# A change to a kernel

A Trainium2 kernel in raw Bass. Each change is traced through the code before it is run; then its result is given, and at the end why.

## The inputs

From the reference program:

~~~python
D_MODEL = 1024
BATCH = 1
SEQ = 1024
DEPTH = 1
DEC_BATCH = 1
DEC_SEQ = 32
PAST_LEN = 2048
CHUNK = 64
N_META = 16
QBLOCK = 128
SB_HEADS = 8
SB_DIM = 64
SB_WIDTH = SB_HEADS * SB_DIM
DF_HEADS = 4
DF_DIM = 64
DF_VDIM = 2 * DF_DIM
DF_QK = 2 * DF_HEADS * DF_DIM
DF_WIDTH = DF_HEADS * DF_VDIM
MIX_WIDTH = SB_WIDTH + DF_WIDTH
IN_COLS = 3 * SB_WIDTH + 2 * DF_QK + DF_WIDTH
ROPE_THETA = 500000.0
ROT_DIM = DF_DIM // 4
N_GROUPS = 4
EXPERTS_PER_GROUP = 8
N_EXPERTS = N_GROUPS * EXPERTS_PER_GROUP
TOP_K_IN_GROUP = 2
D_EXPERT = 256
EPS = 1e-6
kernel_name = 'hymba_stickbreak_diffattn_hmoe_stream_step'
_drawn_inputs = setup_inputs
def setup_inputs(seed: int = 0) -> dict:
    key = jax.random.key(seed)
    ks = jax.random.split(key, 24)
    f32 = jnp.float32
    nrm = lambda k, shape, s=1.0: (jax.random.normal(k, shape, f32) * s)
    return {
        'x_prompt': nrm(ks[0], (BATCH, SEQ, D_MODEL)),
        'x_sample': nrm(ks[1], (DEC_BATCH, DEC_SEQ, D_MODEL)),
        'cache_sb_k': nrm(ks[2], (DEPTH, DEC_BATCH, PAST_LEN, SB_HEADS, SB_DIM)),
        'cache_sb_v': nrm(ks[3], (DEPTH, DEC_BATCH, PAST_LEN, SB_HEADS, SB_DIM)),
        'cache_diff_k': nrm(ks[4], (DEPTH, DEC_BATCH, PAST_LEN, 2 * DF_HEADS, DF_DIM)),
        'cache_diff_v': nrm(ks[5], (DEPTH, DEC_BATCH, PAST_LEN, DF_HEADS, DF_VDIM)),
        'meta_tokens': nrm(ks[6], (N_META, D_MODEL)),
        'norm_mix_g': 1.0 + nrm(ks[7], (DEPTH, D_MODEL), 0.02),
        'w_in': nrm(ks[8], (DEPTH, D_MODEL, IN_COLS), D_MODEL ** -0.5),
        'lambda_q1': nrm(ks[9], (DEPTH, DF_DIM), 0.1),
        'lambda_k1': nrm(ks[10], (DEPTH, DF_DIM), 0.1),
        'lambda_q2': nrm(ks[11], (DEPTH, DF_DIM), 0.1),
        'lambda_k2': nrm(ks[12], (DEPTH, DF_DIM), 0.1),
        'subln_g': 1.0 + nrm(ks[13], (DEPTH, DF_VDIM), 0.02),
        'w_out': nrm(ks[14], (DEPTH, MIX_WIDTH, D_MODEL), MIX_WIDTH ** -0.5),
        'norm_ffn_g': 1.0 + nrm(ks[15], (DEPTH, D_MODEL), 0.02),
        'w_group': nrm(ks[16], (DEPTH, D_MODEL, N_GROUPS), D_MODEL ** -0.5),
        'b_group': nrm(ks[17], (DEPTH, N_GROUPS), 0.01),
        'w_router': nrm(ks[18], (DEPTH, D_MODEL, N_EXPERTS), D_MODEL ** -0.5),
        'b_router': nrm(ks[19], (DEPTH, N_EXPERTS), 0.01),
        'w_gate': nrm(ks[20], (DEPTH, N_EXPERTS, D_MODEL, D_EXPERT), D_MODEL ** -0.5),
        'w_up': nrm(ks[21], (DEPTH, N_EXPERTS, D_MODEL, D_EXPERT), D_MODEL ** -0.5),
        'w_down': nrm(ks[22], (DEPTH, N_EXPERTS, D_EXPERT, D_MODEL), D_EXPERT ** -0.5),
        'final_norm_g': 1.0 + nrm(ks[23], (D_MODEL,), 0.02),
    }
def setup_inputs(seed=0):
    import zlib
    import numpy as np
    out = dict(_drawn_inputs(seed))
    spreads = {}
    factors = {'lambda_q1': 3.285,
     'lambda_k1': 8.0,
     'subln_g': 3.434,
     'b_group': 12.538,
     'b_router': 11.386,
     'final_norm_g': 8.447,
     'cache_sb_k': 2.667,
     'lambda_k2': 3.675,
     'norm_ffn_g': 3.39}
    for name, (base, spread) in spreads.items():
        noise = np.random.default_rng([zlib.crc32(name.encode()), seed]).standard_normal(out[name].shape)
        drawn = base * np.exp(spread * noise) if base else spread * noise
        out[name] = __import__('jax').numpy.asarray(drawn.astype(out[name].dtype))
    for name, factor in factors.items():
        out[name] = (out[name] * factor).astype(out[name].dtype)
    return out
~~~

## The kernel

This version passes the check below. Parts that the changes do not touch are left out, as marked.

~~~python
from contextlib import ExitStack
import numpy as np
import concourse.bass as bass
from concourse import mybir
# ... lines 5 to 10 stand in the diff
ACT = mybir.ActivationFunctionType
AX_X = mybir.AxisListType.X
ds = bass.ds
D = 1024
KC = D // P
SEQ = 1024
META = 16
CHUNK = 64
NS = 32
PAST = 2048
NPR = META + SEQ
FULL = NPR // P
TAIL = NPR - FULL * P
NT = FULL + 1
LAST = NS + TAIL
NTOK = FULL * P + LAST
SBH, SBD = 8, 64
DFH, DFD, DFV = 4, 64, 128
HP = 4
# ... lines 30 to 36 left out
MAXT = NE + (2 * NTOK) // P
# ... lines 38 to 40 left out
def rows_of(t):
    return P if t < FULL else LAST
def shape_constants():
# ... lines 44 to 53 left out
    half = DFD // 8
# ... lines 55 to 79 left out
def build(nc, A):
    with ExitStack() as keep:
        g = {}
        def sb(stack, name, shape, dt=F32):
            return stack.enter_context(nc.sbuf_tensor(name, shape, dt))
        def sem(stack, name):
            return stack.enter_context(nc.semaphore(name))
        g["const"] = sb(keep, "const", [P, NCONST])
        for n, (a, w) in CONST.items():
            g[n] = g["const"][:, a:a + w]
        g["lam"] = sb(keep, "lam", [P, 8])
        g["mixd"] = nc.dram_tensor("mix_scratch", [NTOK, D], F32).ap()
        g["xn2d"] = nc.dram_tensor("normed_scratch", [NTOK, D], F32).ap()
        g["ysd"] = nc.dram_tensor("expert_rows", [2 * NTOK, D], F32).ap()
        g["stores"] = sem(keep, "stores")
        with ExitStack() as att:
# ... lines 96 to 102 stand in the diff
                    g[f"qs_{n}_{w}"] = sb(att, f"qs_{n}_{w}", [P, HP, P])
            with ExitStack() as qs:
                for n in ("sb", "df"):
# ... lines 106 to 111 stand in the diff
                stacked(nc, A, g, st, sb, sem)
        g["h"] = sb(keep, "h", [P, NT, D])
        g["gates"] = sb(keep, "gates", [P, NT, 2])
        g["slot_token"] = sb(keep, "slot_token", [P, MAPT], I32)
        g["slot_row"] = sb(keep, "slot_row", [P, MAPT], I32)
        g["tile_expert"] = sb(keep, "tile_expert", [1, MAPT], I32)
        g["n_tiles"] = sb(keep, "n_tiles", [1, 2], I32)
        g["logits"] = sb(keep, "logits", [P, NT, NG + NE])
        g["w_gu"] = sb(keep, "w_gu", [P, WRING * 2 * KC * DE])
        g["w_dn"] = sb(keep, "w_dn", [P, WRING * EC * D])
        for n in ("gate_in", "up_in", "down_in"):
            g[n] = sem(keep, n)
        with ExitStack() as st:
            mix_out(nc, A, g, st, sb, sem)
        with ExitStack() as st:
            route(nc, A, g, st, sb, sem)
        with ExitStack() as st:
            experts(nc, A, g, st, sb, sem)
        with ExitStack() as st:
# ... lines 131 to 171 stand in the diff
    xs_rows = A["x_sample"].rearrange("a s d -> (a s) d")
# ... lines 173 to 184 stand in the diff
            elif t < FULL:
                sp.dma_start(xt[t % 2][:, :], x_rows[P * t - META:P * t + P - META, :]).then_inc(x_in[t % 2], 16)
# ... lines 187 to 210 stand in the diff
        def square(t):
            m = rows_of(t)
            act.wait_ge(x_in[t % 2], 16 * x_loads(t))
            if t >= 1:
# ... lines 215 to 261 stand in the diff
            nc.gpsimd.tensor_scalar(ss[0:m, t:t + 1], ss[0:m, t:t + 1], 1.0 / D, EPS, ALU.mult, ALU.add) \
                .then_inc(pool_own, 1)
            if t == 0:
                pool.wait_ge(const_in, 16)
            pool.wait_ge(pool_own, t + 1)
            nc.gpsimd.tensor_tensor(rstd[0:m, t:t + 1], ss[0:m, t:t + 1], g["neg_half"][0:m, 0:1], ALU.pow) \
# ... lines 268 to 303 stand in the diff
        def then(ins):
            own[0] += 1
            ins.then_inc(dve_own, 1)
            dve.wait_ge(dve_own, own[0])
# ... lines 308 to 379 stand in the diff
        then(nc.vector.tensor_scalar(lam[:, 4:5], lam[:, 5:6], -LAM_INIT, None, ALU.add))
        then(nc.vector.tensor_scalar(lam[:, 7:8], g["first_map"], -1.0, 1.0, ALU.mult, ALU.add))
        then(nc.vector.scalar_tensor_tensor(lam[:, 6:7], lam[:, 7:8], lam[:, 4:5], g["first_map"],
                                            ALU.mult, ALU.add))
    @blk.tensor
    def _(pe):
        ident = g["ident"]
        def transpose_x(t):
# ... lines 388 to 432 stand in the diff
    return n_stores
def attend(nc, A, g, st, sb, sem):
    jobs = []
    for i in range(FULL):
        for r in range(4):
            jobs += [("S", i, 2 * r), ("S", i, 2 * r + 1), ("Da", i, r), ("Db", i, r)]
    NJ = len(jobs)
    NKP = NPR + 0
    def keys(j):
        kind, i, _ = jobs[j]
        return P * (i + 1) if kind == "S" else min(P * (i + 1) + META, NPR)
# ... lines 444 to 463 left out
    wgroup_of = {u: n for n, u in enumerate([u for u in uses if u[0] == "w"])}
    s_of = {j: n for n, j in enumerate([j for j in range(NJ) if jobs[j][0] == "S"])}
    d_of = {j: n for n, j in enumerate([j for j in range(NJ) if jobs[j][0] != "S"])}
    a_of = {j: n for n, j in enumerate([j for j in range(NJ) if jobs[j][0] == "Db"])}
    pv_of = {j: n for n, j in enumerate([j for j in range(NJ) if groups(j)])}
    def count_to(table, j):
        return sum(1 for x in table if x <= j)
# ... lines 471 to 474 left out
    mix = [sb(st, f"mix{i}", [P, D]) for i in range(2)]
    nm = sb(st, "nm", [P, 2, len(d_of)])
    Z = sb(st, "Z", [P, 2, len(d_of)])
    rZ = sb(st, "rZ", [P, len(d_of)])
    cf = sb(st, "cf", [P, len(a_of)])
    identb = sb(st, "identb", [P, P], BF16)
    maskb = {"S": sb(st, "sb_maskb", [P, P], BF16), "D": sb(st, "df_maskb", [P, P + META], BF16)}
    psZ = st.enter_context(nc.psum_tensor("psZ", [P, 3, 1024], F32))
# ... lines 483 to 488 stand in the diff
    T_full, T_kept, pv_done, o_kept = sem(st, "T_full"), sem(st, "T_kept"), sem(st, "pv_done"), sem(st, "o_kept")
    dve_own, mix_stored = sem(st, "att_dve_own"), [sem(st, f"mix_stored{i}") for i in range(2)]
# ... lines 491 to 496 stand in the diff
        for b in range(2):
            sp.wait_ge(mix_stored[b], 16 * (FULL // 2))
    @blk.tensor
    def _(pe):
        def scores(j):
            kind, i, h = jobs[j]
            grp = "sb" if kind == "S" else "df"
            half = h % 2 if kind == "S" else (kind == "Db") * 1
            pair = h // 2 if kind == "S" else h
            r = slice(64 * half, 64 * half + 64)
            mask = maskb[kind[0]]
# ... lines 508 to 512 left out
            for a in range(0, n, 512):
# ... lines 514 to 521 left out
                lo = max(a, m0)
                last = nc.tensor.matmul(dst, g["qT_" + grp][r, pair, m0:m0 + P], g["kT_" + grp][r, pair, a:b],
                                        start=True, stop=(lo >= b))
                if lo < b:
                    last = nc.tensor.matmul(dst[:, lo - a:b - a], identb[:, :], mask[:, lo - m0:b - m0],
# ... lines 527 to 532 left out
        def transposes(j, n):
            kind = jobs[j][0]
            u = use_of[("w", j, n)]
            if n == 0:
                if kind == "S":
# ... lines 538 to 542 left out
            for x, (a, m) in enumerate(groups(j)[n]):
                last = nc.tensor.transpose(psT[0:m, P * x:P * x + P], C[j % 4][:, a:a + m], g["ident"])
            last.then_inc(T_full, 1)
        def values(j, n):
            kind, i, h = jobs[j]
            grp, w = ("sb", SBD) if kind == "S" else ("df", DFV)
            gr = groups(j)
            pe.wait_ge(T_kept, use_of[("w", j, n)] + 1)
# ... lines 551 to 561 stand in the diff
            if gr:
                transposes(k, 0)
            if k + 3 < NJ:
                scores(k + 3)
            for n in range(1, len(gr)):
                transposes(k, n)
# ... lines 568 to 571 left out
    def _(act):
        def keep_T(use):
# ... lines 574 to 576 left out
            if what == "z":
                nc.scalar.activation(zx[:, j % 4, 0:spill(j)], psT[:, 0:spill(j)], ACT.Copy).then_inc(T_kept, 1)
# ... lines 579 to 617 left out
        def keep_o(j):
            kind, i, h = jobs[j]
# ... lines 620 to 648 left out
    def _(dve):
        own = [0]
        def then(ins):
            own[0] += 1
            ins.then_inc(dve_own, 1)
            dve.wait_ge(dve_own, own[0])
        def row_max(j):
            d, n = d_of[j], min(keys(j), 1024)
            dve.wait_ge(qk_full, j + 1)
            if not spill(j):
                nc.vector.reduce_max(nm[:, 0, d:d + 1], psZ[:, j % 3, 0:n], AX_X, negate=True).then_inc(max_ready, 1)
# ... lines 660 to 665 left out
        def stick(j):
# ... lines 667 to 673 left out
            nc.vector.tensor_tensor(c, z, c, ALU.subtract).then_inc(t_ready, 1)
        def mix_maps(j):
# ... lines 676 to 680 left out
            then(nc.vector.tensor_scalar(cf[:, a:a + 1], Z[:, 0, d - 1:d], rZ[:, d:d + 1], g["lam"][:, 4:5],
                                         ALU.mult, ALU.mult))
            nc.vector.scalar_tensor_tensor(C[j % 4][:, 0:n], C[j % 4][:, 0:n], cf[:, a:a + 1], C[(j - 1) % 4][:, 0:n],
                                           ALU.mult, ALU.add).then_inc(a_ready, 1)
        nc.vector.tensor_copy(identb[:, :], g["ident"])
        nc.vector.tensor_copy(maskb["S"][:, :], g["sb_mask"])
        nc.vector.tensor_copy(maskb["D"][:, :], g["df_mask"]).then_inc(masks_ready, 1)
# ... lines 688 to 695 left out
def stacked(nc, A, g, st, sb, sem):
# ... lines 697 to 703 left out
    def chunks(j):
        return [(a, min(a + 512, keys(j))) for a in range(0, keys(j), 512)]
# ... lines 706 to 747 left out
    psT = st.enter_context(nc.psum_tensor("psTs", [P, 2, 512], F32))
    psO = st.enter_context(nc.psum_tensor("psOs", [P, 2, 512], F32))
    k_in = [sem(st, f"k_in{i}") for i in range(2)]
    v_in = [sem(st, f"v_in{i}") for i in range(2)]
# ... lines 752 to 755 left out
    dve_own, mix_stored = sem(st, "s_own"), sem(st, "s_mix")
    blk = st.enter_context(nc.Block())
    @blk.sync
    def _(sp):
        cache_k = {"sb": A["cache_sb_k"], "df": A["cache_diff_k"]}
        cache_v = {"sb": A["cache_sb_v"], "df": A["cache_diff_v"]}
        def load_k(x):
            grp, n = x
# ... lines 764 to 767 left out
            src = cache_k[grp].rearrange("l b t h d -> (l b t) (h d)")[512 * n:512 * n + 512, :]
            sp.dma_start(Kc[m % 2][:, :, :], src.rearrange("(x p) f -> p x f", p=P)).then_inc(k_in[m % 2], 16)
        def load_v(x):
# ... lines 771 to 774 left out
            _, grp, gi = jobs[j]
            src = cache_v[grp].rearrange("l b t h d -> (l b t) (h d)")[512 * n:512 * n + 512, 256 * gi:256 * gi + 256]
            sp.dma_start(Vc[m % 2][:, :, :], src.rearrange("(x p) f -> p x f", p=P)).then_inc(v_in[m % 2], 16)
# ... lines 778 to 788 left out
        sp.dma_start(g["mixd"][FULL * P:NTOK, :], mix8[:, :]).then_inc(mix_stored, 16)
        sp.wait_ge(mix_stored, 16)
    @blk.tensor
    def _(pe):
        def scores(j):
            who, grp, gi = jobs[j]
            q = g[f"qs_{grp}_{who}"]
            for n, (a, b) in enumerate(chunks(j)):
# ... lines 797 to 800 left out
                if who == "samp" and n == 0:
                    pe.wait_ge(T_kept, use_of[("k", grp, NKT - 1)] + 1)
# ... lines 803 to 811 left out
                    last = nc.tensor.matmul(psZ[:, c % 3, 0:b - a], g["ident"], g["new_mask"][:, 0:b - a],
                                            start=False, stop=True)
# ... lines 814 to 838 left out
                    last = nc.tensor.transpose(psT[0:m, u % 2, P * x:P * x + P], C[:, a:a + m], g["ident"])
# ... lines 840 to 843 left out
        def values(j, n):
            who, grp, gi = jobs[j]
# ... lines 846 to 851 left out
            if (j, n) in vload_of:
                v = vload_of[(j, n)]
                pe.wait_ge(v_in[v % 2], 16 * (v // 2 + 1))
# ... lines 855 to 878 left out
    def _(act):
        def keep_z(j, n):
# ... lines 881 to 888 left out
            nc.scalar.activation(zs[j % 2][:, a:b], psZ[:, c % 3, 0:b - a], ACT.Copy).then_inc(z_kept, 1)
        def exp_ln(j):
            s, n = s_of[j], keys(j)
            act.wait_ge(z_kept, chunk_of[(j, len(chunks(j)) - 1)] + 1)
# ... lines 893 to 907 left out
        def keep_o(j):
            who, grp, gi = jobs[j]
# ... lines 910 to 940 left out
    def _(dve):
        own = [0]
        def then(ins):
            own[0] += 1
            ins.then_inc(dve_own, 1)
            dve.wait_ge(dve_own, own[0])
        def keep_keys(grp):
            for n in range(NKT):
                u = use_of[("k", grp, n)]
                dve.wait_ge(T_full, u + 1)
                if grp == "df" and n == 0:
                    dve.wait_ge(qk_full, chunk_of[(5, len(chunks(5)) - 1)] + 1)
                nc.vector.tensor_copy(kTc[:, :, P * n:P * n + P],
                                      psT[:, u % 2, :].rearrange("p (c k) -> p c k", c=HP)).then_inc(T_kept, 1)
        def keep_w(j, n):
# ... lines 956 to 963 left out
            ps = psT[:, u % 2, :].rearrange("p (x q) -> p x q", q=P)
# ... lines 965 to 971 left out
        def body(j):
            n, z = keys(j), zs[j % 2]
            if jobs[j][1] == "df":
                d = d_of[j]
                dve.wait_ge(z_kept, chunk_of[(j, len(chunks(j)) - 1)] + 1)
                nc.vector.reduce_max(nm[:, d:d + 1], z[:, 0:n], AX_X, negate=True).then_inc(max_ready, 1)
                dve.wait_ge(p_ready, d + 1)
                then(nc.vector.reciprocal(rZ[:, d:d + 1], Z[:, d:d + 1]))
                then(nc.vector.tensor_scalar(rZ[:, d:d + 1], rZ[:, d:d + 1], g["lam"][:, 6:7], None, ALU.mult))
                nc.vector.tensor_scalar(R[:, :], g["fold"], rZ[:, d:d + 1], None, ALU.mult).then_inc(r_ready, 1)
# ... lines 982 to 987 left out
            nc.vector.tensor_tensor(c, z[:, 0:n], c, ALU.subtract).then_inc(t_ready, 1)
# ... lines 989 to 997 left out
def mix_out(nc, A, g, st, sb, sem):
    mixt = [sb(st, f"mixt{i}", [P, D]) for i in range(2)]
    xt = [sb(st, f"xr{i}", [P, D]) for i in range(2)]
# ... lines 1001 to 1008 left out
    junk = sb(st, "junk2", [P, D], BF16)
# ... lines 1010 to 1013 left out
    psT = st.enter_context(nc.psum_tensor("psTm", [P, 2, 512], F32))
# ... lines 1015 to 1022 left out
    y_full, h_ready, h_sq, h_rs, xn_ready = (sem(st, n) for n in ("y_full", "h_ready", "h_sq", "h_rs", "xn2_ready"))
    r_full, r_kept = sem(st, "r_full"), sem(st, "r_kept")
    xn_stored = [sem(st, f"xn_stored{i}") for i in range(2)]
    dve_own, pool_own = sem(st, "m_own"), sem(st, "m_pool_own")
# ... lines 1027 to 1036 left out
        return sum(2 if s in (0, FULL) else 1 for s in range(t % 2, t + 1, 2))
    blk = st.enter_context(nc.Block())
    @blk.sync
    def _(sp):
# ... lines 1041 to 1045 left out
        def load_x(t):
            if t >= 2:
                sp.wait_ge(h_ready, t - 1)
            if t == 0:
                sp.dma_start(xt[0][0:META, :], A["meta_tokens"]).then_inc(x_in[0], 16)
                sp.dma_start(xt[0][META:P, :], x_rows[0:P - META, :]).then_inc(x_in[0], 16)
            elif t < FULL:
                sp.dma_start(xt[t % 2][:, :], x_rows[P * t - META:P * t + P - META, :]).then_inc(x_in[t % 2], 16)
            else:
                sp.dma_start(xt[t % 2][0:NS, :], xs_rows).then_inc(x_in[t % 2], 16)
                sp.dma_start(xt[t % 2][NS:LAST, :], x_rows[SEQ - TAIL:SEQ, :]).then_inc(x_in[t % 2], 16)
# ... lines 1057 to 1067 left out
        sp.dma_start(gffn[:, :], A["norm_ffn_g"].broadcast_to([P, D])).then_inc(small_in, 16)
        sp.dma_start(wr[:, :, 0:NG], A["w_group"][0].rearrange("(p c) n -> p c n", c=KC)).then_inc(small_in, 16)
        sp.dma_start(wr[:, :, NG:], A["w_router"][0].rearrange("(p c) n -> p c n", c=KC)).then_inc(small_in, 16)
# ... lines 1071 to 1074 left out
        for e in range(WRING):
# ... lines 1076 to 1079 left out
            sp.dma_start(gu[:, e, 0], A["w_gate"][0, e].rearrange("(p c) f -> p c f", c=KC)).then_inc(g["gate_in"], 16)
            sp.dma_start(gu[:, e, 1], A["w_up"][0, e].rearrange("(p c) f -> p c f", c=KC)).then_inc(g["up_in"], 16)
# ... lines 1082 to 1088 left out
    def _(pool):
        own = [0]
        def then(ins):
            own[0] += 1
            ins.then_inc(pool_own, 1)
            pool.wait_ge(pool_own, own[0])
# ... lines 1095 to 1105 left out
        def store(t):
            m = rows_of(t)
            pool.wait_ge(xn_ready, t + 1)
# ... lines 1109 to 1119 left out
    def _(act):
# ... lines 1121 to 1127 left out
        def keep_T(use):
# ... lines 1129 to 1132 left out
            nc.scalar.activation(dst[:, 0:4, 0:m], psT[:, 0, 0:4 * m].rearrange("p (c m) -> p c m", c=4),
                                 ACT.Copy).then_inc(T_act, 1)
        def square(t):
            m = rows_of(t)
            act.wait_ge(h_ready, t + 1)
            if t >= 1:
                act.wait_ge(h_sq, t)
            nc.scalar.activation(junk[0:m, :], g["h"][0:m, t, :], ACT.Square,
                                 accum_out=ss[0:m, t, 4:5]).then_inc(h_sq, 1)
# ... lines 1142 to 1156 left out
    def _(dve):
        own = [0]
        def then(ins):
            own[0] += 1
            ins.then_inc(dve_own, 1)
            dve.wait_ge(dve_own, own[0])
# ... lines 1163 to 1182 left out
        def normalise(t):
            m = rows_of(t)
            dve.wait_ge(h_rs, t + 1)
            if t >= 2:
                dve.wait_ge(xn_stored[t % 2], 16 * (t // 2))
                dve.wait_ge(T_full, use_of[("x", t - 2)] + 1)
            swap = "p (f c) -> p c f"
            if t == 0:
                dve.wait_ge(small_in, 80)
            nc.vector.scalar_tensor_tensor(xn2[t % 2][0:m, :].rearrange("p (c f) -> p c f", c=KC),
                                           g["h"][0:m, t, :].rearrange(swap, c=KC), rs[0:m, t, 4:5],
                                           gffn[0:m, :].rearrange(swap, c=KC), ALU.mult, ALU.mult) \
                .then_inc(xn_ready, 1)
# ... lines 1196 to 1223 left out
    def _(pe):
        def transpose(use):
# ... lines 1226 to 1230 left out
            else:
                pe.wait_ge(xn_ready, t + 1)
# ... lines 1233 to 1235 left out
            src = (mixt if use[0] == "m" else xn2)[t % 2]
# ... lines 1237 to 1280 left out
def route(nc, A, g, st, sb, sem):
# ... lines 1282 to 1321 left out
    pairs_ready, counts_full, one_hot_ready, map_full = (sem(st, n) for n in ("pairs", "counts", "one_hot", "map_full"))
    dve_own = sem(st, "r_own")
    blk = st.enter_context(nc.Block())
    @blk.vector
    def _(dve):
        own = [0]
        def then(ins):
            own[0] += 1
            ins.then_inc(dve_own, 1)
            dve.wait_ge(dve_own, own[0])
# ... lines 1332 to 1344 left out
        V.tensor_tensor(ge[:, :, :], GL, gm[:, :, 0:1].to_broadcast([P, NT, NG]), ALU.subtract).then_inc(g_sub, 1)
# ... lines 1346 to 1358 left out
        V.tensor_tensor(dd[:, :], em[:, :, 1], em[:, :, 0], ALU.subtract).then_inc(d_sub, 1)
# ... lines 1360 to 1413 left out
        for n in range(2 * NT):
            V.tensor_scalar(in_row[:, n, :], g["iota"], row_f[:, n:n + 1], g["pair"][:, n:n + 1],
                            ALU.is_equal, ALU.mult).then_inc(one_hot_ready, 1)
# ... lines 1417 to 1430 left out
    def _(act):
# ... lines 1432 to 1436 left out
    def _(pe):
        pe.wait_ge(pairs_ready, 1)
        flat = Ms[:, :, :].rearrange("p t e -> p (t e)")
        nc.tensor.matmul(psA[:, 0:NT * NE], g["before"], flat, start=True, stop=True)
# ... lines 1441 to 1446 left out
def experts(nc, A, g, st, sb, sem):
# ... lines 1448 to 1457 left out
    psX = st.enter_context(nc.psum_tensor("psXe", [P, 2, 512], F32))
# ... lines 1459 to 1463 left out
    xT_full, xT_act, xT_dve = sem(st, "e_xT_full"), sem(st, "e_xT_act"), sem(st, "e_xT_dve")
# ... lines 1465 to 1467 left out
    dve_own, turn = sem(st, "e_own"), sem(st, "turn")
# ... lines 1469 to 1479 left out
    def _(sp):
# ... lines 1481 to 1490 left out
    def _(pool):
# ... lines 1492 to 1531 left out
    def _(pe):
        def transpose_x(t):
            pe.wait_ge(x_in, (t + 1) * 16)
            if not isinstance(t, int) or t >= 1:
                pe.wait_ge(xT_act, t)
                pe.wait_ge(xT_dve, t)
            for c in range(KC):
                last = nc.tensor.transpose(psX[:, c // 4, P * (c % 4):P * (c % 4) + P], xg[:, P * c:P * c + P],
                                           g["ident"])
            last.then_inc(xT_full, 1)
# ... lines 1542 to 1555 left out
                last = nc.tensor.transpose(psH[:, P * c:P * c + P], h[:, P * c:P * c + P], g["ident"])
# ... lines 1557 to 1581 left out
        last = last_tile(pe)
# ... lines 1583 to 1585 left out
    def _(act):
        def keep_xT(t):
            act.wait_ge(xT_full, t + 1)
            nc.scalar.activation(xgT[:, 0:4, :], psX[:, 0, :].rearrange("p (c m) -> p c m", c=4),
                                 ACT.Copy).then_inc(xT_act, 1)
# ... lines 1591 to 1612 left out
    def _(dve):
        def keep_xT(t):
            dve.wait_ge(xT_full, t + 1)
            nc.vector.tensor_copy(xgT[:, 4:8, :], psX[:, 1, :].rearrange("p (c m) -> p c m", c=4)).then_inc(xT_dve, 1)
# ... lines 1617 to 1641 left out
def combine(nc, A, g, st, sb, sem, n_stores):
# ... lines 1643 to 1647 left out
    junk = sb(st, "junk3", [P, D], BF16)
# ... lines 1649 to 1661 left out
    def _(sp):
# ... lines 1663 to 1671 left out
    def _(pool):
# ... lines 1673 to 1700 left out
    def _(dve):
# ... lines 1702 to 1723 left out
    def _(act):
# ... lines 1725 to 1739 left out
def kernel(**inputs):
# ... lines 1741 to 1744 left out
    for name in INS:
        a = np.ascontiguousarray(inputs[name])
        arrays[f"in_{name}"] = a
        aps[name] = nc.dram_tensor(f"in_{name}", a.shape, mybir.dt.from_np(a.dtype), kind="ExternalInput").ap()
    const = np.concatenate(list(shape_constants().values()), axis=1)
    arrays["in_const"] = const
    aps["const"] = nc.dram_tensor("in_const", const.shape, F32, kind="ExternalInput").ap()
    for name, shape in OUTS:
        aps[name] = nc.dram_tensor(f"out_{name}", shape, F32, kind="ExternalOutput").ap()
# ... lines 1754 to 1756 left out
~~~

## The check

Each version is built for the chip and then run in the instruction-level simulator with its race detector on. The run must end, and the outputs must be finite and agree with the reference within bounds. A version can fail by a data race, a semaphore race, a deadlock, NaN or inf, wrong values, a read of memory that it has not written, or a refusal by the build. The simulator fills memory that was never written with NaN and refuses most reads of bytes that still belong to an earlier tile.

## Change 1, to the kernel above

~~~diff
--- before.py
+++ after.py
@@ -5,6 +5,7 @@
 P = 128
 F32 = mybir.dt.float32
 BF16 = mybir.dt.bfloat16
+F32R = mybir.dt.float32r
 I32 = mybir.dt.int32
 U32 = mybir.dt.uint32
 ALU = mybir.AluOpType
@@ -96,7 +97,6 @@
             for n in ("sb", "df"):
                 g["kT_" + n] = sb(att, "kT_" + n, [P, HP, NPR])
                 g["kTnew_" + n] = sb(att, "kTnew_" + n, [P, HP, NS])
-                g["v_" + n] = sb(att, "v_" + n, [P, FULL, 512])
                 g["vtail_" + n] = sb(att, "vtail_" + n, [P, 512])
                 g["vnew_" + n] = sb(att, "vnew_" + n, [P, 512])
                 for w in ("tail", "samp"):
@@ -106,6 +106,8 @@
                     g["qT_" + n] = sb(qs, "qT_" + n, [P, HP, FULL * P])
                 with ExitStack() as st:
                     n_stores = project(nc, A, g, st, sb, sem)
+                for n in ("sb", "df"):
+                    g["v_" + n] = att.enter_context(nc.sbuf_tensor("v_" + n, [P, FULL, 512], F32, side="right"))
                 with ExitStack() as st:
                     attend(nc, A, g, st, sb, sem)
             with ExitStack() as st:
@@ -131,41 +133,55 @@
             combine(nc, A, g, st, sb, sem, n_stores)
 def project(nc, A, g, st, sb, sem):
     KINDS = [("sb", "q"), ("sb", "k"), ("sb", "v"), ("df", "q"), ("df", "k"), ("df", "v")]
-    units = [(cb, t) for cb in range(6) for t in range(NT)]
-    qk_units = [u for u, (cb, t) in enumerate(units) if KINDS[cb][1] != "v"]
+    BW = 256
+    NB = 6 * 512 // BW
+    def kind_of(b):
+        return KINDS[b // 2]
+    units = [(0, 0)]
+    for t in range(1, NT):
+        units += [(0, t), (1, t - 1)]
+    units += [(1, NT - 1)] + [(b, t) for b in range(2, NB) for t in range(NT)]
+    last_unit = {b: u for u, (b, t) in enumerate(units)}
+    first_unit = {b: u for u, (b, t) in reversed(list(enumerate(units)))}
+    split_at = {(0 if b == 1 else last_unit[b - 2]): b for b in range(1, NB)}
+    qk_units = [u for u, (b, t) in enumerate(units) if kind_of(b)[1] != "v"]
     qk_of = {u: n for n, u in enumerate(qk_units)}
-    rope_of = {u: n for n, u in enumerate([u for u in qk_units if KINDS[units[u][0]][0] == "df"])}
-    NAT = 2
-    def stores_of_slot(u):
-        n, count = qk_of[u], 0
-        for m in range(n % NAT, n, NAT):
-            cb, t = units[qk_units[m]]
-            if KINDS[cb][1] == "k":
-                count += 2 if t == FULL else 1
-        return count
+    rope_of = {u: n for n, u in enumerate([u for u in qk_units if kind_of(units[u][0])[0] == "df"])}
+    NAT = 4
+    def uses_nat(u):
+        return u in qk_of or units[u][1] < FULL
+    def nat_stores(u):
+        b, t = units[u]
+        if kind_of(b)[1] == "q" or not uses_nat(u):
+            return 0
+        return 2 if t == FULL else 1
     xt = [sb(st, f"x{i}", [P, D]) for i in range(2)]
-    xn = sb(st, "xn", [P, D])
     gmix = sb(st, "gmix", [P, D])
-    junk = sb(st, "junk", [P, D], BF16)
-    xnT = sb(st, "xnT", [P, KC, NTOK])
-    w = [sb(st, f"w{i}", [P, KC, 512]) for i in range(2)]
-    nat = [sb(st, f"nat{i}", [P, 512]) for i in range(NAT)]
-    rot = sb(st, "rot", [P, 2, 8, 16])
+    xh = sb(st, "xn_hi", [P, KC, NTOK], F32R)
+    xl = sb(st, "xn_lo", [P, KC, NTOK], F32R)
+    w = sb(st, "w", [P, KC // 2, BW])
+    wh = [st.enter_context(nc.sbuf_tensor(f"w_hi{i}", [P, KC, BW], F32R, side="right")) for i in range(2)]
+    wl = [st.enter_context(nc.sbuf_tensor(f"w_lo{i}", [P, KC, BW], F32R, side="right")) for i in range(2)]
+    nat = [sb(st, f"nat{i}", [P, BW]) for i in range(NAT)]
+    rot = sb(st, "rot", [P, 2, 4, 16])
     ss = sb(st, "ss", [P, NT])
     rstd = sb(st, "rstd", [P, NT])
     lamv = sb(st, "lamv", [P, 4, DFD])
     psX = st.enter_context(nc.psum_tensor("psX", [P, 2, 512], F32))
-    psP = st.enter_context(nc.psum_tensor("psP", [P, 4, 512], F32))
+    NPS = 4
+    psP = st.enter_context(nc.psum_tensor("psP", [P, NPS, 512], F32))
+    junk = g["qT_df"][:, 0, :]
     psQ = st.enter_context(nc.psum_tensor("psQ", [P, 2, 512], F32))
     const_in, gmix_in, lam_in = sem(st, "const_in"), sem(st, "gmix_in"), sem(st, "lam_in")
     x_in = [sem(st, f"x_in{i}") for i in range(2)]
-    w_in = [sem(st, f"w_in{i}") for i in range(2)]
+    w_in = sem(st, "w_in")
+    w_hi_ready, w_lo_ready = sem(st, "w_hi_ready"), sem(st, "w_lo_ready")
     squared, rstd_ready, xn_ready = sem(st, "squared"), sem(st, "rstd_ready"), sem(st, "xn_ready")
-    xT_full, xT_kept_act, xT_kept_dve = sem(st, "xT_full"), sem(st, "xT_kept_act"), sem(st, "xT_kept_dve")
+    xT_full, xh_ready, xl_ready = sem(st, "xT_full"), sem(st, "xh_ready"), sem(st, "xl_ready")
     proj_full, proj_kept = sem(st, "proj_full"), sem(st, "proj_kept")
     rope_done, qT_full, qT_kept = sem(st, "rope_done"), sem(st, "qT_full"), sem(st, "qT_kept")
     nat_stored = [sem(st, f"nat_stored{i}") for i in range(NAT)]
-    dve_own, pool_own = sem(st, "dve_own"), sem(st, "pool_own")
+    dve_own, pool_own, qs_zeroed = sem(st, "dve_own"), sem(st, "pool_own"), sem(st, "qs_zeroed")
     lam_sum, lam_exp = sem(st, "lam_sum"), sem(st, "lam_exp")
     n_stores = [0]
     x_rows = A["x_prompt"].rearrange("a s d -> (a s) d")
@@ -173,12 +189,14 @@
     w_dram = A["w_in"][0].rearrange("(c p) n -> p c n", p=P)
     def x_loads(t):
         return sum(2 if s in (0, FULL) else 1 for s in range(t % 2, t + 1, 2))
+    def chunks(half):
+        return slice(KC // 2 * half, KC // 2 * (half + 1))
     blk = st.enter_context(nc.Block())
     @blk.sync
     def _(sp):
         def load_x(t):
             if t >= 2:
-                sp.wait_ge(xn_ready, t - 1)
+                sp.wait_ge(xT_full, t - 1)
             if t == 0:
                 sp.dma_start(xt[0][0:META, :], A["meta_tokens"]).then_inc(x_in[0], 16)
                 sp.dma_start(xt[0][META:P, :], x_rows[0:P - META, :]).then_inc(x_in[0], 16)
@@ -187,24 +205,24 @@
             else:
                 sp.dma_start(xt[t % 2][0:NS, :], xs_rows).then_inc(x_in[t % 2], 16)
                 sp.dma_start(xt[t % 2][NS:LAST, :], x_rows[SEQ - TAIL:SEQ, :]).then_inc(x_in[t % 2], 16)
-        def load_w(cb):
-            if cb >= 2:
-                sp.wait_ge(proj_full, NT * (cb - 1))
-            for c in (0, KC // 2):
-                sp.dma_start(w[cb % 2][:, c:c + KC // 2, :],
-                             w_dram[:, c:c + KC // 2, 512 * cb:512 * cb + 512]).then_inc(w_in[cb % 2], 16)
+        def load_w(b):
+            for half in range(2):
+                if 2 * b + half:
+                    sp.wait_ge(w_lo_ready, 2 * b + half)
+                sp.dma_start(w[:, :, :], w_dram[:, chunks(half), BW * b:BW * b + BW]).then_inc(w_in, 16)
         load_x(0)
+        sp.dma_start(g["const"][:, :], A["const"]).then_inc(const_in, 16)
         sp.dma_start(gmix[:, :], A["norm_mix_g"].broadcast_to([P, D])).then_inc(gmix_in, 16)
-        sp.dma_start(g["const"][:, :], A["const"]).then_inc(const_in, 16)
+        load_w(0)
         load_x(1)
-        load_w(0)
+        load_x(2)
+        load_w(1)
         for n, name in enumerate(("lambda_q1", "lambda_k1", "lambda_q2", "lambda_k2")):
             sp.dma_start(lamv[:, n, :], A[name].broadcast_to([P, DFD])).then_inc(lam_in, 16)
-        for t in range(2, NT):
+        for t in range(3, NT):
             load_x(t)
-        load_w(1)
-        for cb in range(2, 6):
-            load_w(cb)
+        for b in range(2, NB):
+            load_w(b)
     @blk.scalar
     def _(act):
         nc.scalar.preload_act_table_set("natural_log_exp_and_others")
@@ -215,47 +233,57 @@
                 act.wait_ge(squared, t)
             nc.scalar.activation(junk[0:m, :], xt[t % 2][0:m, :], ACT.Square,
                                  accum_out=ss[0:m, t:t + 1]).then_inc(squared, 1)
+        def split_w(b):
+            for half in range(2):
+                act.wait_ge(w_in, 16 * (2 * b + half + 1))
+                nc.scalar.activation(wh[b % 2][:, chunks(half), :], w[:, :, :],
+                                     ACT.Copy).then_inc(w_hi_ready, 1)
         def keep_xT(t):
             m = rows_of(t)
             act.wait_ge(xT_full, t + 1)
-            nc.scalar.activation(xnT[:, 0:4, P * t:P * t + m],
-                                 psX[:, 0, 0:4 * m].rearrange("p (c m) -> p c m", c=4),
-                                 ACT.Copy).then_inc(xT_kept_act, 1)
+            for n in range(2):
+                nc.scalar.activation(xh[:, chunks(n), P * t:P * t + m],
+                                     psX[:, n, 0:4 * m].rearrange("p (c m) -> p c m", c=4),
+                                     ACT.Copy).then_inc(xh_ready, 1)
         def keep_proj(u):
-            cb, t = units[u]
-            group, kind = KINDS[cb]
+            b, t = units[u]
+            group, kind = kind_of(b)
             m = rows_of(t)
             act.wait_ge(proj_full, u + 1)
-            ps = psP[:, u % 4, :]
-            if kind == "v":
-                if t < FULL:
-                    nc.scalar.activation(g["v_" + group][:, t, :], ps, ACT.Copy).then_inc(proj_kept, 1)
-                else:
-                    nc.scalar.activation(g["vtail_" + group][0:TAIL, :], ps[NS:LAST, :], ACT.Copy)
-                    nc.scalar.activation(g["vnew_" + group][0:NS, :], ps[0:NS, :], ACT.Copy).then_inc(proj_kept, 1)
+            ps = psP[:, u % NPS, 0:BW]
+            if not uses_nat(u):
+                cols = slice(BW * (b % 2), BW * (b % 2) + BW)
+                nc.scalar.activation(g["vtail_" + group][0:TAIL, cols], ps[NS:LAST, :], ACT.Copy)
+                nc.scalar.activation(g["vnew_" + group][0:NS, cols], ps[0:NS, :], ACT.Copy).then_inc(proj_kept, 1)
                 return
-            n = qk_of[u]
-            if n >= NAT:
-                act.wait_ge(qT_full, n - NAT + 1)
-                if stores_of_slot(u):
-                    act.wait_ge(nat_stored[n % NAT], 16 * stores_of_slot(u))
-            nc.scalar.activation(nat[n % NAT][0:m, :], ps[0:m, :], ACT.Copy,
+            before = [s for s in range(u % NAT, u, NAT) if uses_nat(s)]
+            if before and before[-1] in qk_of:
+                act.wait_ge(qT_full, qk_of[before[-1]] + 1)
+            if sum(map(nat_stores, before)):
+                act.wait_ge(nat_stored[u % NAT], 16 * sum(map(nat_stores, before)))
+            nc.scalar.activation(nat[u % NAT][0:m, :], ps[0:m, :], ACT.Copy,
                                  scale=QSCALE if kind == "q" else 1.0).then_inc(proj_kept, 1)
         square(0)
+        split_w(0)
         square(1)
         keep_xT(0)
-        for u in range(len(units)):
-            if u < NT:
-                if u + 1 < NT:
-                    keep_xT(u + 1)
-                if u + 2 < NT:
-                    square(u + 2)
+        for u, (b, t) in enumerate(units):
+            if b == 0:
+                if t + 1 < NT:
+                    keep_xT(t + 1)
+                if t + 2 < NT:
+                    square(t + 2)
             keep_proj(u)
-            if u == NT:
+            if u in split_at:
+                split_w(split_at[u])
+            if u == first_unit[2]:
                 act.wait_ge(lam_sum, 1)
                 nc.scalar.activation(g["lam"][:, 2:4], g["lam"][:, 0:2], ACT.Exp).then_inc(lam_exp, 1)
     @blk.gpsimd
     def _(pool):
+        for group in ("sb", "df"):
+            for who in ("samp", "tail"):
+                nc.gpsimd.memset(g[f"qs_{group}_{who}"][:, :, :], 0.0).then_inc(qs_zeroed, 1)
         for t in range(NT):
             m = rows_of(t)
             pool.wait_ge(squared, t + 1)
@@ -268,36 +296,30 @@
                 .then_inc(rstd_ready, 1)
         k_out = {"sb": ("sb_k_prompt", "sb_k_sample"), "df": ("diff_k_prompt", "diff_k_sample")}
         v_out = {"sb": ("sb_v_prompt", "sb_v_sample"), "df": ("diff_v_prompt", "diff_v_sample")}
-        for u, (cb, t) in enumerate(units):
-            group, kind = KINDS[cb]
+        for u, (b, t) in enumerate(units):
+            group, kind = kind_of(b)
             if kind == "q":
                 continue
             names = (k_out if kind == "k" else v_out)[group]
-            prompt, samp = (A[n].rearrange("l b t h d -> (l b t) (h d)") for n in names)
-            if kind == "k" and group == "df":
+            cols = slice(BW * (b % 2), BW * (b % 2) + BW)
+            prompt, samp = (A[n].rearrange("l b t h d -> (l b t) (h d)")[:, cols] for n in names)
+            if u in rope_of:
                 pool.wait_ge(rope_done, rope_of[u] + 1)
             else:
                 pool.wait_ge(proj_kept, u + 1)
-            if kind == "v":
-                done = g["stores"]
-                if t < FULL:
-                    pool.dma_start(prompt[P * t:P * t + P, :], g["v_" + group][:, t, :]).then_inc(done, 16)
-                    n_stores[0] += 1
-                else:
-                    pool.dma_start(samp, g["vnew_" + group][0:NS, :]).then_inc(done, 16)
-                    pool.dma_start(prompt[FULL * P:NPR, :], g["vtail_" + group][0:TAIL, :]).then_inc(done, 16)
-                    n_stores[0] += 2
+            if not uses_nat(u):
+                pool.dma_start(samp, g["vnew_" + group][0:NS, cols]).then_inc(g["stores"], 16)
+                pool.dma_start(prompt[FULL * P:NPR, :], g["vtail_" + group][0:TAIL, cols]).then_inc(g["stores"], 16)
+                n_stores[0] += 2
+                continue
+            src, done = nat[u % NAT], nat_stored[u % NAT]
+            if t < FULL:
+                pool.dma_start(prompt[P * t:P * t + P, :], src[:, :]).then_inc(done, 16)
             else:
-                n = qk_of[u] % NAT
-                if t < FULL:
-                    pool.dma_start(prompt[P * t:P * t + P, :], nat[n][:, :]).then_inc(nat_stored[n], 16)
-                else:
-                    pool.dma_start(samp, nat[n][0:NS, :]).then_inc(nat_stored[n], 16)
-                    pool.dma_start(prompt[FULL * P:NPR, :], nat[n][NS:LAST, :]).then_inc(nat_stored[n], 16)
+                pool.dma_start(samp, src[0:NS, :]).then_inc(done, 16)
+                pool.dma_start(prompt[FULL * P:NPR, :], src[NS:LAST, :]).then_inc(done, 16)
         for n in range(NAT):
-            total = sum((2 if units[u][1] == FULL else 1) for u in qk_units
-                        if qk_of[u] % NAT == n and KINDS[units[u][0]][1] == "k")
-            pool.wait_ge(nat_stored[n], 16 * total)
+            pool.wait_ge(nat_stored[n], 16 * sum(nat_stores(u) for u in range(n, len(units), NAT)))
     @blk.vector
     def _(dve):
         own = [0]
@@ -308,72 +330,84 @@
         def normalise(t):
             m = rows_of(t)
             dve.wait_ge(rstd_ready, t + 1)
-            if t >= 1:
-                dve.wait_ge(xT_full, t)
-            nc.vector.scalar_tensor_tensor(xn[0:m, :], xt[t % 2][0:m, :], rstd[0:m, t:t + 1], gmix[0:m, :],
+            nc.vector.scalar_tensor_tensor(xt[t % 2][0:m, :], xt[t % 2][0:m, :], rstd[0:m, t:t + 1], gmix[0:m, :],
                                            ALU.mult, ALU.mult).then_inc(xn_ready, 1)
+        def split_w(b):
+            for half in range(2):
+                dve.wait_ge(w_hi_ready, 2 * b + half + 1)
+                nc.vector.tensor_tensor(wl[b % 2][:, chunks(half), :], w[:, :, :],
+                                        wh[b % 2][:, chunks(half), :].bitcast(F32), ALU.subtract) \
+                    .then_inc(w_lo_ready, 1)
         def keep_xT(t):
             m = rows_of(t)
-            dve.wait_ge(xT_full, t + 1)
-            nc.vector.tensor_copy(xnT[:, 4:8, P * t:P * t + m],
-                                  psX[:, 1, 0:4 * m].rearrange("p (c m) -> p c m", c=4)).then_inc(xT_kept_dve, 1)
+            for n in range(2):
+                dve.wait_ge(xh_ready, 2 * t + n + 1)
+                nc.vector.tensor_tensor(xl[:, chunks(n), P * t:P * t + m],
+                                        psX[:, n, 0:4 * m].rearrange("p (c m) -> p c m", c=4),
+                                        xh[:, chunks(n), P * t:P * t + m].bitcast(F32), ALU.subtract) \
+                    .then_inc(xl_ready, 1)
         def rope(u):
-            cb, t = units[u]
+            b, t = units[u]
             m = rows_of(t)
             dve.wait_ge(proj_kept, u + 1)
-            v = nat[qk_of[u] % NAT][0:m, :].rearrange("p (h d) -> p h d", h=8)
+            v = nat[u % NAT][0:m, :].rearrange("p (h d) -> p h d", h=4)
             x = v[:, :, 0:16]
             if rope_of[u] >= 1:
                 dve.wait_ge(rope_done, rope_of[u])
-            cos = g["cos"][0:m, 16 * t:16 * t + 16].unsqueeze(1).to_broadcast([m, 8, 16])
-            sin = g["sin"][0:m, 16 * t:16 * t + 16].unsqueeze(1).to_broadcast([m, 8, 16])
+            cos = g["cos"][0:m, 16 * t:16 * t + 16].unsqueeze(1).to_broadcast([m, 4, 16])
+            sin = g["sin"][0:m, 16 * t:16 * t + 16].unsqueeze(1).to_broadcast([m, 4, 16])
             nc.vector.tensor_tensor(rot[0:m, 0], x, cos, ALU.mult)
             then(nc.vector.tensor_tensor(rot[0:m, 1], x, sin, ALU.mult))
             nc.vector.tensor_tensor(v[:, :, 0:8], rot[0:m, 0, :, 0:8], rot[0:m, 1, :, 8:16], ALU.subtract)
             nc.vector.tensor_tensor(v[:, :, 8:16], rot[0:m, 0, :, 8:16], rot[0:m, 1, :, 0:8],
                                     ALU.add).then_inc(rope_done, 1)
         def keep_qT(u):
-            cb, t = units[u]
-            group, kind = KINDS[cb]
+            b, t = units[u]
+            group, kind = kind_of(b)
             n = qk_of[u]
             m = rows_of(t)
             dve.wait_ge(qT_full, n + 1)
-            ps = psQ[:, n % 2, 0:4 * m].rearrange("p (c m) -> p c m", c=4)
+            ps = psQ[:, n % 2, 0:2 * m].rearrange("p (c m) -> p c m", c=2)
+            pairs = slice(2 * (b % 2), 2 * (b % 2) + 2)
             if t < FULL:
-                last = nc.vector.tensor_copy(g[f"{kind}T_{group}"][:, :, P * t:P * t + P], ps)
+                last = nc.vector.tensor_copy(g[f"{kind}T_{group}"][:, pairs, P * t:P * t + P], ps)
             elif kind == "k":
-                nc.vector.tensor_copy(g["kT_" + group][:, :, FULL * P:NPR], ps[:, :, NS:LAST])
-                last = nc.vector.tensor_copy(g["kTnew_" + group][:, :, :], ps[:, :, 0:NS])
+                nc.vector.tensor_copy(g["kT_" + group][:, pairs, FULL * P:NPR], ps[:, :, NS:LAST])
+                last = nc.vector.tensor_copy(g["kTnew_" + group][:, pairs, :], ps[:, :, 0:NS])
             else:
-                for who, a, b in (("samp", 0, NS), ("tail", NS, LAST)):
-                    for p in range(HP):
+                dve.wait_ge(qs_zeroed, 4)
+                for who, lo, hi in (("samp", 0, NS), ("tail", NS, LAST)):
+                    for i in range(2):
+                        p = 2 * (b % 2) + i
                         for half in range(2):
                             c = 32 * (2 * (p % 2) + half)
                             r = slice(64 * half, 64 * half + 64)
-                            last = nc.vector.tensor_copy(g[f"qs_{group}_{who}"][r, p, c:c + b - a], ps[r, p, a:b])
+                            last = nc.vector.tensor_copy(g[f"qs_{group}_{who}"][r, p, c:c + hi - lo], ps[r, i, lo:hi])
             last.then_inc(qT_kept, 1)
-        for group in ("sb", "df"):
-            for who in ("samp", "tail"):
-                then(nc.vector.memset(g[f"qs_{group}_{who}"][:, :, :], 0.0))
         dve.wait_ge(gmix_in, 16)
         normalise(0)
+        split_w(0)
         keep_xT(0)
         normalise(1)
-        dve.wait_ge(lam_in, 64)
-        for n in range(2):
-            then(nc.vector.tensor_tensor(lamv[:, 2 * n, :], lamv[:, 2 * n, :], lamv[:, 2 * n + 1, :], ALU.mult))
-            red = nc.vector.reduce_sum(g["lam"][:, n:n + 1], lamv[:, 2 * n, :], AX_X)
-        red.then_inc(lam_sum, 1)
-        for u, (cb, t) in enumerate(units):
-            if u < NT:
-                if u + 1 < NT:
-                    keep_xT(u + 1)
-                if u + 2 < NT:
-                    normalise(u + 2)
+        for u, (b, t) in enumerate(units):
+            if b == 0:
+                if t + 1 < NT:
+                    keep_xT(t + 1)
+                if t + 2 < NT:
+                    normalise(t + 2)
             if u in rope_of:
                 rope(u)
             if u >= 1 and u - 1 in qk_of:
                 keep_qT(u - 1)
+            if u in split_at:
+                split_w(split_at[u])
+            if u == first_unit[2]:
+                dve.wait_ge(lam_in, 64)
+                for n in range(2):
+                    then(nc.vector.tensor_tensor(lamv[:, 2 * n, :], lamv[:, 2 * n, :], lamv[:, 2 * n + 1, :],
+                                                 ALU.mult))
+                    red = nc.vector.reduce_sum(g["lam"][:, n:n + 1], lamv[:, 2 * n, :], AX_X)
+                red.then_inc(lam_sum, 1)
         dve.wait_ge(lam_exp, 1)
         lam = g["lam"]
         then(nc.vector.tensor_tensor(lam[:, 5:6], lam[:, 3:4], lam[:, 2:3], ALU.subtract))
@@ -388,45 +422,45 @@
             m = rows_of(t)
             pe.wait_ge(xn_ready, t + 1)
             if t >= 1:
-                pe.wait_ge(xT_kept_act, t)
-                pe.wait_ge(xT_kept_dve, t)
+                pe.wait_ge(xl_ready, 2 * t)
             for c in range(KC):
                 last = nc.tensor.transpose(psX[:, c // 4, (c % 4) * m:(c % 4) * m + m],
-                                           xn[0:m, P * c:P * c + P], ident[0:m, 0:m])
+                                           xt[t % 2][0:m, P * c:P * c + P], ident[0:m, 0:m])
             last.then_inc(xT_full, 1)
         def products(u):
-            cb, t = units[u]
-            m = rows_of(t)
-            if t == 0:
-                pe.wait_ge(w_in[cb % 2], 32 * (cb // 2 + 1))
-            if cb == 0:
-                pe.wait_ge(xT_kept_act, t + 1)
-                pe.wait_ge(xT_kept_dve, t + 1)
-            if u >= 4:
-                pe.wait_ge(proj_kept, u - 3)
+            b, t = units[u]
+            m = rows_of(t)
+            if b == 0:
+                pe.wait_ge(xl_ready, 2 * (t + 1))
+            if u >= NPS:
+                pe.wait_ge(proj_kept, u - NPS + 1)
             for c in range(KC):
-                last = nc.tensor.matmul(psP[0:m, u % 4, :], xnT[:, c, P * t:P * t + m], w[cb % 2][:, c, :],
-                                        start=(c == 0), stop=(c == KC - 1))
+                if u == first_unit[b] and c in (0, KC // 2):
+                    pe.wait_ge(w_lo_ready, 2 * b + c // (KC // 2) + 1)
+                tok = slice(P * t, P * t + m)
+                for x, y, first, final in ((xh, wh, c == 0, False), (xh, wl, False, False),
+                                           (xl, wh, False, c == KC - 1)):
+                    last = nc.tensor.matmul(psP[0:m, u % NPS, 0:BW], x[:, c, tok], y[b % 2][:, c, :],
+                                            start=first, stop=final)
             last.then_inc(proj_full, 1)
         def transpose_qk(u):
-            cb, t = units[u]
             n = qk_of[u]
-            m = rows_of(t)
+            m = rows_of(units[u][1])
             if u in rope_of:
                 pe.wait_ge(rope_done, rope_of[u] + 1)
             else:
                 pe.wait_ge(proj_kept, u + 1)
             if n >= 2:
                 pe.wait_ge(qT_kept, n - 1)
-            for c in range(HP):
+            for c in range(2):
                 last = nc.tensor.transpose(psQ[:, n % 2, c * m:c * m + m],
-                                           nat[n % NAT][0:m, P * c:P * c + P], ident[0:m, 0:m])
+                                           nat[u % NAT][0:m, P * c:P * c + P], ident[0:m, 0:m])
             last.then_inc(qT_full, 1)
         pe.wait_ge(const_in, 16)
         transpose_x(0)
-        for u in range(len(units)):
-            if u + 1 < NT:
-                transpose_x(u + 1)
+        for u, (b, t) in enumerate(units):
+            if b == 0 and t + 1 < NT:
+                transpose_x(t + 1)
             products(u)
             if u >= 1 and u - 1 in qk_of:
                 transpose_qk(u - 1)
@@ -483,6 +517,7 @@
     psT = st.enter_context(nc.psum_tensor("psT", [P, 512], F32))
     psO = st.enter_context(nc.psum_tensor("psO", [P, 512], F32))
     masks_ready = sem(st, "masks_ready")
+    v_in = {grp: [sem(st, f"v_in_{grp}{n}") for n in range(FULL // 2)] for grp in ("sb", "df")}
     qk_full, exp_done, ln_done = sem(st, "qk_full"), sem(st, "exp_done"), sem(st, "ln_done")
     t_ready, w_ready = sem(st, "t_ready"), sem(st, "w_ready")
     max_ready, p_ready, a_ready = sem(st, "max_ready"), sem(st, "p_ready"), sem(st, "a_ready")
@@ -491,6 +526,11 @@
     blk = st.enter_context(nc.Block())
     @blk.sync
     def _(sp):
+        for n in range(FULL // 2):
+            for grp, out in (("sb", "sb_v_prompt"), ("df", "diff_v_prompt")):
+                rows = A[out].rearrange("l b t h d -> (l b t) (h d)")[2 * P * n:2 * P * (n + 1), :]
+                sp.dma_start(g["v_" + grp][:, 2 * n:2 * n + 2, :], rows.rearrange("(t p) n -> p t n", p=P)) \
+                    .then_inc(v_in[grp][n], 16)
         for i in range(FULL):
             sp.wait_ge(o_kept, 12 * (i + 1))
             sp.dma_start(g["mixd"][P * i:P * i + P, :], mix[i % 2][:, :]).then_inc(mix_stored[i % 2], 16)
@@ -551,11 +591,15 @@
             if n == 0 and pv_of[j]:
                 pe.wait_ge(o_kept, pv_of[j])
             for x, (a, m) in enumerate(gr[n]):
+                if a < FULL * P and a // (2 * P) >= v_loads[grp]:
+                    pe.wait_ge(v_in[grp][a // (2 * P)], 16)
+                    v_loads[grp] += 1
                 v = g["v_" + grp][0:m, a // P, w * h:w * h + w] if a < FULL * P else \
                     g["vtail_" + grp][0:m, w * h:w * h + w]
                 last = nc.tensor.matmul(psO[:, 0:w], wT[wgroup_of[("w", j, n)] % 3][0:m, x, :], v,
                                         start=(n == 0 and x == 0), stop=(n == len(gr) - 1 and x == len(gr[n]) - 1))
             last.then_inc(pv_done, 1)
+        v_loads = {"sb": 0, "df": 0}
         pe.wait_ge(masks_ready, 1)
         for k in range(-3, NJ):
             gr = groups(k) if k >= 0 else []
~~~

### Trace

1. The hunks, in order.
- `F32R` is added. `v_sb` and `v_df` leave the early allocation and come back after `project` with `side="right"`.
- `project` set-up: `BW = 256`, `NB = 12`, interleaved `units`, `split_at`, `NAT = 4`. New tiles are `xh`, `xl`, a single `w`, `wh[2]`, `wl[2]`. `junk` becomes `qT_df[:, 0, :]`. New semaphores are `w_in`, `w_hi_ready`, `w_lo_ready`, `xh_ready`, `xl_ready`, `qs_zeroed`.
- SP: `load_x` waits on `xT_full`; `load_w` goes in halves through `w`; the loads are reordered.
- ACT: `split_w` and `keep_xT` write the hi parts; `keep_proj` sends V through `nat`; the lambda Exp moves to `u == first_unit[2]`.
- Pool: takes over the `qs` memsets and stores from `nat` by column halves.
- DVE: `normalise` in place, lo parts, 4-head `rope`, and the lambda sums moved into the unit loop.
- PE: three matmuls per chunk into `psP`, two transposes into `psQ`.
- `attend`: V reloaded from the outputs on `v_in`.

2. Unit numbers. NT = 9, LAST = 48, NTOK = 1072. Unit (0,0) is u=0, (0,t) is u=2t-1 and (1,t-1) is u=2t, so (0,8)=15, (1,7)=16, (1,8)=17. Block b≥2 holds u = 9b..9b+8, 108 units in all. `first_unit[1]=2`, `first_unit[2]=18`, `last_unit[0]=15`, `last_unit[1]=17`. This gives `split_at` = {0:1, 15:2, 17:3, 26:4, ..., 89:11}.

3. Space. Bytes per partition during `project`: `kT` 2×16640, `kTnew` 2×512, `vtail`/`vnew` 4×2048, `qs` 4×2048, `qT` 2×16384, together 83456. Inside `project`: `xt` 8192, `gmix` 4096, `xh`+`xl` 2×34304 = 68608, `w` 4096, `wh`+`wl` 32768, `nat` 4096, `rot` 512, `ss`/`rstd` 72, `lamv` 1024, together 123464. The sum is 206920, plus 32 for `lam`, against about 212992 usable per the Trainium skill's "SBUF — State Buffer". That leaves about 6040 bytes for `const`, whose width NCONST is left out. The old version held about 184.6 KB at this point, so the passing code does not bound it. The total cannot be formed and a refusal stays open. PSUM is 2+4+2 = 8 banks as before.

4. Operands. `xh`, `wh` are written as `F32R` by ACT and read back through `.bitcast(F32)`; `xl`, `wl` are written as `F32R` by DVE. DVE `keep_xT` has one PSUM input (`psX`) and one SBUF input. `split_w` has two SBUF inputs, both from partition 0. The matmul output is `[m, 256]` fp32, inside one bank, with `start` only at c=0 on (xh, wh). Whether the builder takes `F32R` outputs from ACT and DVE, the Trainium skill does not say. This stays open.

5. Does the start of `project` make progress? SP issues x0, const, gmix, then w(0) half 0; half 1 needs `w_lo_ready>=1`. ACT runs `square(0)`, then `split_w(0)` half 0 gives `w_hi_ready=1`. DVE runs `normalise(0)`, then `split_w(0)` half 0 gives `w_lo_ready=1`. Half 1 follows and both reach 2. `load_x(2)` needs `xT_full>=1`, which PE gives after `xn_ready>=1`. `load_w(1)` needs `w_lo_ready>=2` then 3; ACT and DVE run `split_w(1)` at the end of u=0, behind x1 and x2, both already issued. These trips all run.

6. Does SP block x loads behind weights? `load_x(3..8)` come after `load_w(1)`, which completes at u=0. `load_w(2)` half 0 needs `w_lo_ready>=4` (given at u=0), half 1 needs 5, given at u=15. All x loads are issued earlier, so u=15 is reachable. `load_x(t)` waits `xT_full>=t-1`, the transpose of tile t-2, which is the last reader of that slot after the in-place `normalise`.

7. Is `w` overwritten early? `sp.wait_ge(w_lo_ready, 2*b+half)` follows DVE's read, which follows ACT's read through `w_hi_ready`. One DMA is in flight on `w_in` at a time. For `wh[b%2]`: `split_w(2)` comes after `keep_proj(15)`, whose `act.wait_ge(proj_full, 16)` covers block 0's last matmuls. DVE's `wl` write follows through `w_hi_ready`. `split_w(11)` at u=89 waits the same way on block 9.

8. PSUM banks of `psX`. ACT reads bank 0, increments `xh_ready`, then reads bank 1. DVE reads bank 0 after `xh_ready>=2t+1` and bank 1 after `2t+2`, so the two engines never share a bank. PE rewrites only after `xl_ready>=2t`.

9. The lambda block, DVE side. At u=18 (b=2, sb k, t=0) the loop body order is `keep_qT(17)`, no split, then the lambda sums and `red.then_inc(lam_sum, 1)`. Unit 17 is sb q, so `17 in qk_of` holds, and `keep_qT(17)` waits `qT_full>=18`. PE gives that in `transpose_qk(17)`, issued after `products(18)`. `products(18)` needs `w_lo_ready>=5,6` (u=15) and `proj_kept>=15`. `transpose_qk(17)` needs `proj_kept>=18` and `qT_kept>=16`.

10. The lambda block, ACT side. ACT does `keep_proj(17)`, giving `proj_kept=18`, then `split_w(3)`, then `keep_proj(18)`, then waits on `lam_sum`. Is there a cycle? `split_w(3)` half 1 needs the load behind `w_lo_ready>=7`, from DVE `split_w(3)` at u=17, after `keep_qT(16)`. That needs `transpose_qk(16)` after `products(17)`, with `proj_kept>=17`, already given. `keep_proj(18)` needs `qT_full>=15`. DVE reaches `lam_sum` without anything from ACT past `keep_proj(17)`, so the chain is free of a cycle.

11. `junk` aliasing. The last `square(8)` writes `qT_df[0:48, 0, :]` at u=11. `keep_qT` first writes `qT_df` at u=55, for unit 54. The chain `squared` → pool → `rstd_ready` → `dve.wait_ge(rstd_ready, 9)` orders them. Blocks 6 and 7 write pairs 0:2 and 2:4 over all 1024 columns, so no junk survives.

12. `nat` ring. Unit u uses slot u%4. For u=22, `before[-1]=18`: the wait `qT_full>=19` covers the transpose and `nat_stored[2]>=16` covers its one store. Two stores share a semaphore only at t=8, and the wait is for both. V tail units 44, 53, 98, 107 skip `nat`, and `before` filters them out. For df k, pool waits `rope_done`. The final pool waits use the same `nat_stores` sum. Nine-unit blocks give `n_stores[0]` = 8, passed to `combine` in the list.

13. Removed DVE memsets. Their `then` waits go; `dve.wait_ge(qs_zeroed, 4)` precedes the `qs` copies at units 15, 17, 62, 71. Pair index `p = 2*(b%2)+i` and `ps[r, i, ...]` match the 256-column halves. The last `keep_qT` is for unit 89, run at u=90.

14. `attend`. `prompt[...]` V rows 0..1023 are stored from `nat` in both column halves, and pool's closing `nat_stored` waits cover them. The order between those waits and SP's reload rests on the block boundary. Key tiles rise in order, so `v_loads` waits on `v_in[grp][0..3]` each before first use; a Db job at i=1 reaching a=256 waits on index 1. SBUF in `attend` holds the same V size as before.

15. Weighing. No certain fault is found: progress, ring waits and bank order all close on printed lines. Open are the SBUF total with about 6040 bytes for `const`, the `F32R` writes, and the reload across blocks. The constants named (`ident`, masks, `cos`, `sin`, `fold`, `before`, `iota`) look large against that room: `ident` 128, `sb_mask` 128, `df_mask` 144 and `cos`+`sin` 288, with `fold`, `before`, `iota` on top; a guess of roughly 1100 columns, 4400 bytes, fits narrowly. The riskiest new access is the rewrite of `wh`/`wl`, closed by `act.wait_ge(proj_full, u + 1)` ahead of `split_w`. A pass is forecast, with a build refusal the likeliest alternative.

Verdict before the run: it passes the check (chance of passing: 62 in 100).

### Result

The version passed the check.

## Why change 1 passed

A near version deadlocked:

~~~text
DeadlockException: Deadlock detected!
simulate(): machine quiescent with 29 timeline(s) still parked — deadlock:
  core 0 I-1404: parked on SemWait { wait: SyncWait { sync_type: semaphore, id: 111, ant_name: Some("xn_ready"), wait_mode: sem_ge_imm, wait_value: Some(3), wait_reg: None }, receive_overhead_ns: 12 }
  core 0 I-142: parked on SemWait { wait: SyncWait { sync_type: semaphore, id: 104, ant_name: Some("x_in0"), wait_mode: sem_ge_imm, wait_value: Some(48), wait_reg: None }, receive_overhead_ns: 4 }
[cut]
~~~

From that version to this one:

~~~diff
--- before.py
+++ after.py
@@ -216,8 +216,9 @@
         load_w(0)
         load_x(1)
+        load_x(2)
         load_w(1)
         for n, name in enumerate(("lambda_q1", "lambda_k1", "lambda_q2", "lambda_k2")):
             sp.dma_start(lamv[:, n, :], A[name].broadcast_to([P, DFD])).then_inc(lam_in, 16)
-        for t in range(2, NT):
+        for t in range(3, NT):
             load_x(t)
         for b in range(2, NB):
~~~

The tightest place is the order of SP's waits at the start of `project`. `load_w(1)` half 1 blocks SP on `sp.wait_ge(w_lo_ready, 2 * b + half)` with value 3. DVE gives that only in `split_w(1)`, at the end of u=0, because `split_at[0]` is 1. Earlier in the same trip DVE runs `normalise(2)`, which needs `rstd_ready` 3, and ACT runs `square(2)`, which needs `x_in[0]` at `16 * x_loads(2)` = 16×3 = 48. So x tile 2 must be issued before SP parks in `load_w(1)`. The line `load_x(2)` ahead of `load_w(1)` does this. Its own wait, `xT_full` 1, depends only on x0, `const` and `gmix`, all issued already.

The near version loaded tile 2 in `range(2, NT)`, behind `load_w(1)`, which closes a cycle: SP waits for `w_lo_ready` 3, DVE sits in `normalise(2)`, ACT sits in `square(2)`. The message agrees: I-142 is parked on `x_in0` at 48, likely ACT's `square(2)`, and I-1404 on `xn_ready` at 3, likely PE's `transpose_x(2)`. The rule comes from the code: each engine's waits block what follows on it, so no wait may stand ahead of a load that its increment needs. A chip run was not run.

The trace in hindsight. Step 5 decided it: `split_w(1)` runs "behind x1 and x2, both already issued", exactly the order the near version broke.

Step 3 is false in "The old version held about 184.6 KB at this point, so the passing code does not bound it". The old version held 83456 bytes, plus 32768 for `v_sb` and `v_df`, plus 91720 inside `project`, together 207944. That is 1024 more than the new 206920, so by byte count the passing code did leave room for `const`.

Step 10 is false in "DVE reaches `lam_sum` without anything from ACT past `keep_proj(17)`". DVE's `split_w(3)` at u=17 waits for `w_hi_ready` 7 and 8, which ACT gives in its own `split_w(3)`, after `keep_proj(17)`. There is still no cycle, because ACT runs that split before it waits on `lam_sum`.

Step 15 carried over step 3's doubt about the left-out NCONST; the 1100 columns were a guess. Step 14 rested on the block boundary. The pass settles, for the build and simulator only, the SBUF fit, the `F32R` writes by ACT and DVE, and the V reload order.

To carry over. When a double-buffered load becomes a single staging tile whose DMA waits on a consumer engine, list what that consumer must run before its increment and check that every load it needs is issued ahead of that wait on the same queue.
